# A change to a kernel

A Trainium2 kernel in Tile for eight cores. Each change is traced through the code before it is run; then its result is given, and at the end why.

## The inputs

From the reference program:

~~~python
D_MODEL = 1024
BATCH = 1
SEQ = 256
DEPTH = 2
N_MIXERS = 2
S5_GROUP = 16
S5_GROUPS = D_MODEL // S5_GROUP
S5_STATE = 64
HEAD_DIM = 64
N_HEADS = D_MODEL // HEAD_DIM
D_ATTN = N_HEADS * HEAD_DIM
DILATED_PAIRS = ((128, 1), (512, 4), (2048, 16))
N_DIL_GROUPS = len(DILATED_PAIRS)
ATTN_BLOCK = 128
N_BUCKETS = 32
MAX_DISTANCE = 2048
D_FF = ((8 * D_MODEL // 3 + 127) // 128) * 128
N_EXPERTS = 8
TOP_K = 2
D_FF_EXPERT = 7 * D_MODEL // 2
N_S5_LAYERS = (DEPTH + 1) // 2
N_ATTN_LAYERS = DEPTH // 2
DEEPNORM_ALPHA = (2 * DEPTH) ** 0.25
DEEPNORM_BETA = (8 * DEPTH) ** -0.25
LN_EPS = 1e-5
NEG_INF = -1e30
kernel_name = 'hybrid_s5_dilated_attn_moe_deepnorm'
~~~

The reference program's inputs, by name, type and shape, before any split over the cores:

~~~text
x: bfloat16 [1, 256, 1024]
s5_w_in: bfloat16 [1, 1024, 1024]
s5_a_re: bfloat16 [1, 64, 64]
s5_a_im: bfloat16 [1, 64, 64]
s5_log_dt: bfloat16 [1, 64]
s5_b_re: bfloat16 [1, 64, 64, 16]
s5_b_im: bfloat16 [1, 64, 64, 16]
s5_c_re: bfloat16 [1, 64, 16, 64]
s5_c_im: bfloat16 [1, 64, 16, 64]
s5_d: bfloat16 [1, 1024]
s5_w_glu: bfloat16 [1, 1024, 2048]
attn_w_qkv: bfloat16 [1, 1024, 9216]
attn_w_o: bfloat16 [1, 1024, 1024]
rel_bias: bfloat16 [32, 16]
ffn_w1: bfloat16 [1, 1024, 2816]
ffn_w3: bfloat16 [1, 1024, 2816]
ffn_w2: bfloat16 [1, 2816, 1024]
moe_w_router: bfloat16 [1, 1024, 8]
moe_w1: bfloat16 [1, 8, 1024, 3584]
moe_w3: bfloat16 [1, 8, 1024, 3584]
moe_w2: bfloat16 [1, 8, 3584, 1024]
ln_g: bfloat16 [2, 2, 1024]
ln_b: bfloat16 [2, 2, 1024]
~~~

## The kernel

This version passes the check below. Parts that the changes do not touch are left out, as marked.

~~~python
import math
import numpy as np
import ml_dtypes
import concourse.bass as bass
from concourse import mybir
bf = mybir.dt.bfloat16
f32 = mybir.dt.float32
i32 = mybir.dt.int32
DepSync = mybir.DependencyClass.Sync
DepReason = mybir.DependencyReason.DATA
DependencyInfo = mybir.DependencyInfo
ACT = mybir.ActivationFunctionType
ALU = mybir.AluOpType
AX = mybir.AxisListType
ALPHA = 4 ** 0.25
EPS = 1e-5
NEG = -1e30
DIL = (1, 4, 16)
def input_shard_spec():
    A = ("core_a", "core_b", "hbm")
    B = ("core_a", "core_b")
    return {
# ... lines 23 to 41 left out
def _bucket(d):
    d = np.maximum(d, 0)
    large = 16 + (np.log(np.maximum(d, 1) / 16) / math.log(2048 / 16) * 16).astype(np.int64)
    large = np.minimum(large, 31)
    return np.where(d < 16, d, large).astype(np.int32)
def _consts():
    p = np.arange(128)
    ident = np.eye(128)
# ... lines 50 to 65 left out
def _onehot():
    m = np.arange(384)
    d = 255 - m
    oh = np.zeros((33, 3, 384))
    for g, dil in enumerate(DIL):
        ok = (d >= 0) & (d % dil == 0)
        if dil == 1:
            ok &= d <= 128
        b = _bucket(np.maximum(d, 0))
        oh[b[ok], g, m[ok]] = 1
        oh[32, g, ~ok] = NEG
    return oh.reshape(33, 1152).astype(ml_dtypes.bfloat16)
def kernel(tc, ins, outs):
    nc = tc.nc
    ET = mybir.EngineType
    G = [list(range(8))]
    V, SC, GP, PE = nc.vector, nc.scalar, nc.gpsimd, nc.tensor
    R1, R3, R2, RP, END = 0, 57344, 114688, 172032, 211456
    with tc.sbuf_pool(name="arena", bufs=1) as A, tc.psum_pool(name="ps", bufs=1) as PS, \
            tc.manual_schedule(engines={ET.SP, ET.PE, ET.Activation, ET.DVE}):
        off = {}
        class Region:
            def __init__(self, lo, hi):
                self.at, self.hi = lo, hi
            def __call__(self, shape, dt, name, n=1):
                off[name] = self.at
                size = (int(np.prod(shape[1:])) * (2 if dt == bf else 4) + 31) // 32 * 32
                out = []
                for i in range(n):
                    assert self.at + size <= self.hi, (name, self.at, size, self.hi)
                    out.append(A.tile(shape, dt, name="%s%d" % (name, i), offset=self.at))
                    self.at += size
                return out if n > 1 else out[0]
        def bank(name):
            return PS.tile([128, 512], f32, name=name, tag="a", bufs=3)
        def bbank(name):
            return PS.tile([128, 1024], bf, name=name, tag="a", bufs=3)
        def wide(name):
            return PS.tile([128, 1024], f32, name=name, tag="w", bufs=2)
        def exchange(dst, src, pat, kind):
            with tc.collective(replica_groups=G, shared_outs=[dst], sems=1) as cc:
                (r,) = cc.sems
                n = cc.remote_dma_broadcast_einops(dst, src, remote_sem=r, **{kind: pat})
                cc.wait_inc(r, n, acquire=[dst])
        def ag(dst, src):
            exchange(dst, src, "R p f -> S p R f", "repeat")
        def ag_rows(dst, src):
            exchange(dst, src, "R a b d -> S (R a) b d", "repeat")
        def a2a(dst, src):
            exchange(dst, src, "R p S c -> S p R c", "rearrange")
        chain = []
        def load(out, in_, depth=4):
            i = nc.sync.dma_start(out=out, in_=in_)
            if len(chain) >= depth:
                tc.add_manual_dep(i.ins, chain[-depth].ins.name, DependencyInfo(DepSync, DepReason))
            chain.append(i)
        flat_ = lambda t: t[:].rearrange("p k t -> p (k t)")
        def stt(out, a, s, b, op0=ALU.mult, op1=ALU.add):
            V.scalar_tensor_tensor(out, a, s, b, op0, op1)
        S1, S3, S2, SP_ = Region(R1, R3), Region(R3, R2), Region(R2, RP), Region(RP, END)
        pid_s = nc.sync.partition_id()
# ... lines 127 to 133 left out
        SC.dma_start(out=a4[:, 0], in_=ins["s5_a_re"][0].rearrange("(j g) p -> (g p) j", j=4))
# ... lines 135 to 141 left out
        ident, iota = cst[:, 0:128], cst[:, 128:384]
# ... lines 143 to 173 left out
        def warm(n):
            scratch = PS.tile([128, 512], f32, name="scratch", tag="d", bufs=1)
            for _ in range(n):
                PE.matmul(scratch[:, 0:384], ident, cst[:, 0:384], start=True, stop=True)
        MAGIC = 12582912.0
        T = lambda n: S1([128, 4], f32, n)
# ... lines 180 to 183 left out
        TB = S3([128, 4, 3, 256], bf, "TB")
# ... lines 185 to 188 left out
        BT = S3([128, 8, 128], bf, "BT")
        CT = S3([128, 4, 128], bf, "CT")
        CN = S3([128, 4, 128], bf, "CN")
# ... lines 192 to 197 left out
        def table_ops(j):
            return [lambda: V.tensor_scalar(rt[j][:], iota, fr[:, j:j + 1], None, ALU.mult),
                    lambda: V.tensor_scalar(rk[j][:], rt[j][:], MAGIC, -MAGIC, ALU.add, ALU.add),
                    lambda: V.tensor_sub(rt[j][:], rt[j][:], rk[j][:])]
        def table_act(j):
            SC.activation(rk[j][:], rt[j][:], ACT.Abs)
            SC.activation(TB[:, j, 2], rt[j][:], ACT.Sin, scale=2 * math.pi)
            SC.activation(TB[:, j, 1], rk[j][:], ACT.Sin, scale=-2 * math.pi, bias=hpi[:])
            SC.activation(TB[:, j, 0], rt[j][:], ACT.Sin, scale=-2 * math.pi)
        def window(j):
            t = TB[:, j, 0]
            return bass.AP(tensor=t.tensor, offset=t.offset, ap=[list(t.ap[0]), [256, 2], [256, 2], [1, 256]])
        def xhalf(a):
            px = bbank("px")
            for k in range(8):
                PE.transpose(px[:, k * 128:(k + 1) * 128], xin[a][:, k * 128:(k + 1) * 128], ident)
            SC.copy(xT[:, :, a * 128:(a + 1) * 128], px[:].rearrange("p (k t) -> p k t", k=8))
        SC.preload_act_table_set("natural_log_exp_and_others")
        SC.activation(dt[:], l4[:], ACT.Exp)
# ... lines 217 to 227 left out
        to = [o for j in range(4) for o in table_ops(j)]
# ... lines 229 to 236 left out
        qib = qi[:].unsqueeze(2).to_broadcast([128, 4, 16])
        qo = [lambda: V.tensor_mul(s2[:], sh1[:], sh1[:]),
              lambda: V.tensor_mul(abi[:], mag[:], sn1[:]),
              lambda: V.tensor_scalar(cs[:], s2[:], -2.0, 1.0, ALU.mult, ALU.add),
              lambda: V.tensor_mul(t4[:], abi[:], lim),
              lambda: V.tensor_mul(abr[:], mag[:], cs[:]),
              lambda: V.tensor_mul(t2[:], abi[:], lre[:]),
              lambda: stt(t3[:], abr[:], -1.0, lre[:], ALU.add, ALU.mult),
              lambda: stt(t1[:], abr[:], -1.0, lim, ALU.add, ALU.mult),
              lambda: V.tensor_add(qr[:], t3[:], t4[:]),
              lambda: V.tensor_sub(qi[:], t2[:], t1[:]),
              lambda: V.tensor_mul(qr[:], qr[:], den[:]),
              lambda: V.tensor_mul(qi[:], qi[:], den[:]),
              lambda: V.tensor_mul(b1[0][:], bri[:, 0], qrb),
              lambda: V.tensor_mul(b1[1][:], bri[:, 1], qib),
              lambda: V.tensor_mul(b1[2][:], bri[:, 1], qrb),
              lambda: V.tensor_mul(b1[3][:], bri[:, 0], qib),
              lambda: V.tensor_sub(bb[:, 0], b1[0][:], b1[1][:]),
              lambda: V.tensor_add(bb[:, 1], b1[2][:], b1[3][:])]
        to[3]()
        for i in range(9):
# ... lines 258 to 261 left out
        for c in range(2):
            for eng, j0 in ((V, 0), (GP, 2)):
                eng.tensor_mul(bblk[:, c, j0:j0 + 2], bb[:, c, j0:j0 + 2].unsqueeze(2).to_broadcast([128, 2, 8, 16]),
                               mskb[:, j0:j0 + 2].unsqueeze(3).to_broadcast([128, 2, 8, 16]))
        for o in to[9:]:
            o()
        V.tensor_copy(dskf[:], dsk[:])
        V.tensor_scalar(dd[:], ident, dskf[:], None, ALU.mult)
        for c in range(2):
            GP.tensor_mul(cblk[:, c], cri[:, c].unsqueeze(1).to_broadcast([128, 8, 64]),
                          mskc.unsqueeze(2).to_broadcast([128, 8, 64]))
        pu = wide("pu")
        for k in range(8):
            PE.matmul(pu[:, 0:256], win[:, k], xT[:, k], start=(k == 0), stop=(k == 7))
        SC.copy(uT[:], pu[:, 0:256])
        table_act(1)
        pb1 = bbank("pb1")
        for i in range(8):
            PE.transpose(pb1[:, i * 128:(i + 1) * 128], bblk[:, i % 2, i // 2].rearrange("p g c -> p (g c)"), ident)
        for c in range(2):
            V.tensor_copy(BT[:, c * 4:c * 4 + 4].rearrange("p a b -> p (a b)"), pb1[:, c * 512:(c + 1) * 512])
        py = wide("py")
        bu = S3([128, 2, 256], bf, "bu", 4)
        M = S3([128, 2, 2, 256], bf, "M", 2)
        g_ = S3([128, 2, 256], bf, "g_", 4)
        P_ = S3([128, 2, 2, 256], bf, "P_", 4)
        def bu_mm(j):
            pj = bank("pj")
            PE.matmul(pj[:, 0:256], BT[:, 2 * j], uT[:], start=True, stop=True)
            PE.matmul(pj[:, 256:512], BT[:, 2 * j + 1], uT[:], start=True, stop=True)
            SC.copy(bu[j][:].rearrange("p a b -> p (a b)"), pj[:])
        pvs = {}
        def pre(j):
            V.tensor_mul(M[j % 2][:], window(j), bu[j][:].unsqueeze(1).to_broadcast([128, 2, 2, 256]))
            pvs[j] = bank("pv")
            for x_ in range(2):
                PE.matmul(pvs[j][:], ident, M[j % 2][:, :, x_], start=(x_ == 0), stop=(x_ == 1))
        def scan(j):
            mb_ = mag[:, j:j + 1].to_broadcast([128, 256])
            for o in range(2):
                V.tensor_tensor_scan(g_[j][:, o], mb_, pvs[j][:, o * 256:(o + 1) * 256], 0.0, ALU.mult, ALU.add)
        def post(j):
            (V if j >= 3 else GP).tensor_mul(P_[j][:], window(j), g_[j][:].unsqueeze(1).to_broadcast([128, 2, 2, 256]))
        def cmm(j):
            for o, w_ in ((0, CT), (1, CN)):
                for x_ in range(2):
                    PE.matmul(py[:, 0:256], w_[:, j], P_[j][:, o, x_], start=False, stop=(j == 3 and o == 1 and x_ == 1))
        bu_mm(0)
        bu_mm(1)
        pre(0)
        pt = bbank("pt_ln")
        PE.transpose(pt[:, 0:64], lnrow[:], ident[0:64, 0:64])
        lnf = SP_([128, 2, 4, 8], f32, "lnf")
        bv = S1([2, 1152], bf, "bv")
        pb = wide("pbias")
        pbs = (pb[0:2, 0:384], pb[0:2, 512:896], PS.tile([128, 512], f32, name="pbc", tag="d", bufs=1)[0:2, 0:384])
        for g in range(3):
            PE.matmul(pbs[g], rb[:], oh[:, g * 384:(g + 1) * 384], start=True, stop=True)
        table_act(2)
        SC.copy(lnf[:].rearrange("p a b c -> p (a b c)"), pt[:, 0:64])
        bu_mm(2)
        pre(1)
        scan(0)
        post(0)
        bu_mm(3)
        table_act(3)
        scan(1)
        post(1)
        pre(2)
        pre(3)
        pc1 = bbank("pc1")
        for i in range(8):
            PE.transpose(pc1[:, i * 128:(i + 1) * 128], cblk[:, i // 4, (i % 4) * 2:(i % 4) * 2 + 2].rearrange("p g c -> p (g c)"), ident)
        SC.copy(CT[:].rearrange("p b c -> p (b c)"), pc1[:, 0:512])
        SC.activation(CN[:].rearrange("p b c -> p (b c)"), pc1[:, 512:1024], ACT.Copy, scale=-1.0)
        for g in range(3):
            SC.copy(bv[:, g * 384:(g + 1) * 384], pbs[g])
        SC.preload_act_table_set("gelu_apprx_tanh_and_others")
        PE.matmul(py[:, 0:256], dd[:], uT[:], start=True, stop=False)
        scan(2)
        post(2)
        cmm(0)
        cmm(1)
        warm(6)
        scan(3)
        post(3)
        cmm(2)
        cmm(3)
        gT = S3([128, 256], bf, "gT")
        SC.activation(gT[:], py[:, 0:256], ACT.Gelu_apprx_tanh)
        XT = SP_([128, 8, 256], bf, "XT", 2)
        gA = XT[0]
        ag(gA[:], gT[:])
        SC.preload_act_table_set("silu_and_others")
        res0 = SP_([128, 8, 32], bf, "res0")
        V.tensor_copy(res0[:], xT[:, :, bass.ds(pid_v * 32, 32)])
        bscr = nc.dram_tensor("bscr", [2, 3, 384], bf)
        bm = SP_([128, 6, 256], bf, "bm")
        wglu = S3([128, 8, 256], bf, "wglu")
        load(wglu[:], ins["s5_w_glu"][0].rearrange("(k p) c -> p k c", p=128))
        wqkv = S2([128, 8, 9, 128], bf, "wqkv")
        wo = S2([128, 1024], bf, "wo")
        qz = S2([128, 3, 2, 256], bf, "qz")
        kT = S2([128, 3, 256], bf, "kT")
        vz = S2([128, 2, 3, 2, 128], bf, "vz")
        pp = S2([128, 768], bf, "pp", 2)
        pT = S2([128, 6, 128], bf, "pT", 2)
        dg = S2([128, 128], bf, "dg", 4)
        oT = S2([128, 256], bf, "oT")
        assert S2.at <= R2 + 37376
        F2 = Region(R2 + 37376, RP)
        fw1 = F2([128, 8, 352], bf, "fw1")
        fw3 = F2([128, 8, 352], bf, "fw3")
        fw2 = F2([128, 3, 1024], bf, "fw2")
        hid = F2([128, 3, 256], bf, "hid")
        fsl = F2([128, 256], bf, "fsl")
        x2c = Region(R2 + 37376, RP)([128, 8, 256], bf, "x2c")
        for k in (0, 4):
            load(fw1[:, k:k + 4], ins["ffn_w1"][0, k * 128:(k + 4) * 128].rearrange("(k p) f -> p k f", p=128))
        for k in (0, 4):
            load(fw3[:, k:k + 4], ins["ffn_w3"][0, k * 128:(k + 4) * 128].rearrange("(k p) f -> p k f", p=128))
        load(fw2[:, 0:2], ins["ffn_w2"][0, 0:256].rearrange("(k p) f -> p k f", p=128))
        load(fw2[0:96, 2], ins["ffn_w2"][0, 256:352])
        wq = ins["attn_w_qkv"][0].rearrange("(k p) (i c) -> p k i c", p=128, i=9)
        for i in range(9):
            load(wqkv[:, :, i, :], wq[:, :, i, bass.ds(pid_s * 128, 128)])
            if i == 5:
                nc.sync.dma_start(out=bscr[:].rearrange("h g m -> h (g m)"), in_=bv[:])
        load(wo[:], ins["attn_w_o"][0])
        bsrc = bscr[0, 0]
        nc.sync.dma_start(out=bm[:], in_=bass.AP(tensor=bsrc.tensor, offset=bsrc.offset, ap=[[1, 128], [384, 6], [1, 256]]))
        w2 = {}
        def load_w2s(which):
            for i in which:
                w2[i] = Region(R2 + i * 7168, RP)([128, 7, 512], bf, "w2_%d_" % i)
                load_w2(i, w2[i])
        def load_w(w_, nm):
            for e in range(2):
                for k in range(8):
                    for c in range(2):
                        load(w_[e][k][:, c * 896:(c + 1) * 896], ins[nm][0, e, k * 128:(k + 1) * 128, c * 896:(c + 1) * 896])
        def load_w2(i, w):
            h, e, q = i // 4, i // 2 % 2, i % 2
            v = ins["moe_w2"][0, e, :, h * 512:(h + 1) * 512].rearrange("(f p) d -> p f d", p=128)
            for f0, f1 in ((0, 2), (2, 4), (4, 6), (6, 7)):
                load(w[:, f0:f1], v[:, q * 7 + f0:q * 7 + f1])
        W1R = Region(R1, R3)
        w1 = [W1R([128, 1792], bf, "w1_%d_" % e, 8) for e in range(2)]
        load_w(w1, "moe_w1")
        warm(26)
        vgs = S3([128, 8, 64], bf, "vgs")
        for i in range(2):
            pg = bank("pg")
            for k in range(8):
                PE.matmul(pg[:, 0:256], wglu[:, k, i * 128:(i + 1) * 128], gA[:, k], start=(k == 0), stop=(k == 7))
            (V.tensor_copy if i else SC.copy)(vgs[:, :, i * 32:(i + 1) * 32], pg[:, 0:256].rearrange("p (s t) -> p s t", s=8))
        vgr = S3([128, 8, 64], bf, "vgr")
        sv = S3([128, 8, 32], f32, "sv")
        V.tensor_scalar(sv[:], res0[:], ALPHA, None, ALU.mult)
        a2a(vgr[:], vgs[:])
        warm(20)
        th = S3([128, 4, 64], f32, "th")
        SC.activation(th[:], vgr[:, 4:8], ACT.Tanh, scale=0.5)
# ... lines 425 to 428 left out
        zz = SP_([128, 8, 64], bf, "zz")
        ob = SP_([128, 8, 32], bf, "ob", 2)
        rs = SP_([128, 3, 32], f32, "rs")
        V.tensor_scalar(flat_(hb), vgr[:, 0:4].rearrange("p a c -> p (a c)"), 0.5, None, ALU.mult)
        stt(flat_(hb), flat_(th), 1.0, flat_(hb), ALU.add, ALU.mult)
        V.tensor_add(flat_(z), flat_(hb), flat_(sv))
        W3R = Region(R3, R2)
        w3 = [W3R([128, 1792], bf, "w3_%d_" % e, 8) for e in range(2)]
        load_w(w3, "moe_w3")
        res = SP_([128, 8, 32], f32, "res")
        def layer_norm(idx, o, wn=0):
            SC.activation(zz[:, :, 32:64], z[:], ACT.Square)
            V.tensor_copy(zz[:, :, 0:32], z[:])
            pm = bank("pm")
            for k in range(8):
                PE.matmul(pm[:, 0:64], onesm[:], zz[:, k], start=(k == 0), stop=(k == 7))
            warm(wn)
            SC.activation(rs[:, 0], pm[:, 0:32], ACT.Square)
            V.tensor_sub(zc[:], z[:], pm[:, 0:32].unsqueeze(1).to_broadcast([128, 8, 32]))
            stt(rs[:, 1], pm[:, 32:64], EPS, rs[:, 0], ALU.add, ALU.subtract)
            SC.activation(rs[:, 2], rs[:, 1], ACT.Ln, bias=epsv[:])
            SC.activation(rs[:, 2], rs[:, 2], ACT.Exp, scale=-0.5)
            V.tensor_mul(zc[:], zc[:], lnf[:, 0, idx].unsqueeze(2).to_broadcast([128, 8, 32]))
            V.tensor_mul(zc[:], zc[:], rs[:, 2].unsqueeze(1).to_broadcast([128, 8, 32]))
            V.tensor_add(o[:], zc[:], lnf[:, 1, idx].unsqueeze(2).to_broadcast([128, 8, 32]))
            if idx < 3:
                GP.tensor_add(res[:], zc[:], lnf[:, 1, idx].unsqueeze(2).to_broadcast([128, 8, 32]))
        flat = lambda t: t[:].rearrange("p k t -> p (k t)")
        layer_norm(0, ob[0], 30)
        x1T = XT[1]
        ag(x1T[:], flat(ob[0]))
        SC.preload_act_table_set("silu_and_others")
        def kslice(t, k):
            return t[:, :, k * 32:(k + 1) * 32]
        RED = SP_.at
        part = SP_([128, 8, 8, 32], bf, "part")
        got = SP_([128, 8, 256], bf, "got")
        def reduce_to_owner(mk, res, two=None):
            pks = []
            if two:
                pks = [(kp, bank("pk")) for kp in range(3)]
                for pk in pks:
                    two([pk], (0, 1))
            for kp in range(4):
# ... lines 473 to 475 left out
                elif two:
                    pk = bank("pk")
                    two([(kp, pk)], (0, 1, 2))
                else:
                    pk = bank("pk")
                    for i in range(2):
                        mk(kp * 2 + i, pk[:, i * 256:(i + 1) * 256])
                (V.tensor_copy if kp % 2 else SC.copy)(
                    part[:, :, kp * 2:kp * 2 + 2, :], pk[:].rearrange("p (k s t) -> p s k t", k=2, s=8))
            a2a(got[:], part[:].rearrange("p s k t -> p s (k t)"))
            warm(14)
            pr = bank("pr")
            for s in range(8):
                PE.matmul(pr[:, 0:256], ident, got[:, s], start=(s == 0), stop=(s == 7))
            stt(flat(z), flat(res), ALPHA, pr[:, 0:256])
        for f in range(3):
            n = 128 if f < 2 else 96
            ph = bank("ph")
            for c, w_ in enumerate((fw1, fw3)):
                for k in range(8):
                    PE.matmul(ph[0:n, c * 256:(c + 1) * 256], w_[:, k, f * 128:f * 128 + n], kslice(x1T, k), start=(k == 0), stop=(k == 7))
            SC.activation(fsl[0:n], ph[0:n, 0:256], ACT.Silu)
            V.tensor_mul(hid[0:n, f], fsl[0:n], ph[0:n, 256:512])
        SC.preload_act_table_set("natural_log_exp_and_others")
        def ffn2(pks, fs):
            for kp, pk in pks:
                for i in range(2):
                    k = kp * 2 + i
                    for f in fs:
                        n = 128 if f < 2 else 96
                        PE.matmul(pk[:, i * 256:(i + 1) * 256], fw2[0:n, f, k * 128:(k + 1) * 128], hid[0:n, f], start=(i == 0 and f == 0), stop=(i == 1 and f == 2))
        reduce_to_owner(None, res, ffn2)
        layer_norm(1, ob[1], 30)
        x2T = XT[0]
        ag(x2T[:], flat(ob[1]))
        GP.memset(qz[:], 0.0)
        GP.memset(vz[:], 0.0)
        V.tensor_copy(x2c[:].rearrange("p k (r t) -> p r k t", r=8), x2T[:].rearrange("p r (k t) -> p r k t", k=8))
        for g in range(3):
            pq = bank("pq")
            for c in range(2):
                for k in range(8):
                    PE.matmul(pq[:, c * 256:(c + 1) * 256], wqkv[:, k, g * 3 + c], kslice(x2T, k), start=(k == 0), stop=(k == 7))
            SC.activation(qz[0:64, g, 0], pq[0:64, 0:256], ACT.Copy, scale=0.125)
            SC.activation(qz[64:128, g, 1], pq[64:128, 0:256], ACT.Copy, scale=0.125)
            V.tensor_copy(kT[:, g], pq[:, 256:512])
        pp = pp + Region(R2 + 41472, R2 + 43008)([128, 384], bf, "ppb", 2)
        pT = pT + Region(R2 + 43008, RP)([128, 3, 128], bf, "pTb", 2)
        mx = SP_([128, 4], f32, "mx")
        sm = SP_([128, 4], f32, "sm")
        units = [(1, 0), (1, 1), (0, 0), (0, 1)]
        psc = {}
        for u, (qt, h) in enumerate(units):
            nk = 128 * (qt + 1)
            psc[u] = wide("psc") if qt else bank("psc")
            for g in range(3):
                o = psc[u][:, g * nk:(g + 1) * nk]
                PE.matmul(o, qz[:, g, h, qt * 128:(qt + 1) * 128], kT[:, g, 0:nk], start=True, stop=False)
                PE.matmul(o, anti, bm[:, h * 3 + g, 256 - nk:256], start=False, stop=True)
            V.tensor_reduce(mx[:, u:u + 1], psc[u][:, 0:3 * nk], AX.X, ALU.max, negate=True)
            SC.activation(pp[u][:, 0:3 * nk], psc[u][:, 0:3 * nk], ACT.Exp, bias=mx[:, u:u + 1], accum_out=sm[:, u:u + 1])
        for a in range(2):
            pvv = PS.tile([128, 512], f32, name="pvv", tag="d", bufs=1) if a == 0 else bank("pvv")
            for k in range(8):
                PE.matmul(pvv[:, 0:384], x2c[:, k, a * 128:(a + 1) * 128], wqkv[:, k, 2::3, :], start=(k == 0), stop=(k == 7))
            pv4 = pvv[:, 0:384].rearrange("p (g h c) -> p g h c", g=3, h=2)
            for u in (2 * a, 2 * a + 1):
                V.reciprocal(sm[:, u:u + 1], sm[:, u:u + 1])
                V.tensor_scalar(dg[u][:], ident, sm[:, u:u + 1], None, ALU.mult)
            V.tensor_copy(vz[:, a, :, 0, 0:64], pv4[:, :, 0])
            (V.tensor_copy if a == 0 else SC.copy)(vz[:, a, :, 1, 64:128], pv4[:, :, 1])
        po = PS.tile([128, 512], f32, name="po", tag="d", bufs=1)
        def attend(u):
            qt, h = units[u]
            ptp = wide("ptp") if qt else bank("ptp")
            for b0 in range(qt + 1):
                for b in range(3):
                    PE.matmul(ptp[:, b0 * 512 + b * 128:b0 * 512 + (b + 1) * 128], pp[u][:, (b0 * 3 + b) * 128:(b0 * 3 + b + 1) * 128], dg[u][:], start=True, stop=True)
                (V.tensor_copy if b0 else SC.copy)(pT[u][:, b0 * 3:b0 * 3 + 3].rearrange("p a b -> p (a b)"), ptp[:, b0 * 512:b0 * 512 + 384])
        def pv(u):
            qt, h = units[u]
            nb = 3 * (qt + 1)
            for b in range(nb):
                g, kt = b // (qt + 1), b % (qt + 1)
                PE.matmul(po[:, qt * 128:(qt + 1) * 128], vz[:, kt, g, h], pT[u][:, b], start=(h == 0 and b == 0), stop=(h == 1 and b == nb - 1))
        for u in range(4):
            attend(u)
        for u in range(4):
# ... lines 564 to 566 left out
        def wo_mm(k, o):
            PE.matmul(o, wo[:, k * 128:(k + 1) * 128], oT[:], start=True, stop=True)
        reduce_to_owner(wo_mm, res)
        load_w2s((0, 1, 2, 3, 4))
        x3o = ob[0]
        layer_norm(2, x3o)
        SC.preload_act_table_set("silu_and_others")
        pl = bank("pl")
        for b in range(2):
            for k in range(8):
# ... lines 577 to 583 left out
        s12 = SP_([16, 2], f32, "s12")
        SC.copy(lg[:].rearrange("p b e -> p (b e)"), pl[0:16, 0:16])
        for b in range(2):
            V.max(t8[:, b], pl[0:16, b * 8:b * 8 + 8])
# ... lines 588 to 597 left out
        V.tensor_scalar(rk8[:], rk8[:], 1.5, 0.5, ALU.is_lt, ALU.mult)
        gs = SP_([16, 2, 8], f32, "gs")
        stt(gs[:], gl[:], 1.0, rk8[:], ALU.add, ALU.mult)
        MP = Region(RED, SP_.hi)
        xg = MP([128, 2, 8, 256], bf, "xg")
        assert MP.at <= SP_.at
        gAll = SP_([128, 2, 8], f32, "gAll")
        xt3 = Region(off["XT"], off["XT"] + 4096)([16, 2, 1024], bf, "xt3")
        for b in range(2):
            px = bbank("px3")
            for k in range(8):
                PE.transpose(px[0:16, k * 128:(k + 1) * 128], x3o[:, k, b::2], ident)
            (V.tensor_copy if b else SC.copy)(xt3[:, b], px[0:16])
        x3 = SP_([128, 2, 1024], bf, "x3")
        print("SP", SP_.at, END)
        with tc.collective(replica_groups=G, shared_outs=[gAll[:], x3[:]], sems=2) as cc:
            rows = "R a b d -> S (R a) b d"
            n1 = cc.remote_dma_broadcast_einops(x3[:], xt3[:], remote_sem=cc.sems[1], repeat=rows)
            n0 = cc.remote_dma_broadcast_einops(gAll[:], gs[:], remote_sem=cc.sems[0], repeat=rows)
            cc.wait_inc(cc.sems[0], n0, acquire=[gAll[:]])
            cc.wait_inc(cc.sems[1], n1, acquire=[x3[:]])
        warm(20)
        mp = [bank("mp%d" % i) for i in range(3)]
        for i in range(3):
            V.memset(mp[i][:], 0.0)
        XR = Region(off["XT"], off["XT"] + 8192)
        act0 = XR([128, 14, 256], bf, "act0")
        act1 = Region(R1, R3)([128, 14, 256], bf, "act1")
        gt = SP_([128, 2, 2], f32, "gt")
        own2 = gAll[:, :, bass.ds((pid_v // 2) * 2, 2)]
        sel = SP_([128, 2, 2], f32, "sel")
        selb = SP_([128, 2, 2], bf, "selb")
        V.tensor_scalar(selb[:], own2, 0.0, None, ALU.is_gt)
        V.tensor_scalar(sel[:], own2, 0.0, None, ALU.is_gt)
        V.tensor_copy(gt[:], own2)
        ppos = wide("ppos")
        PE.matmul(ppos[:, 4:6], onesb[:], selb[:, 0], start=True, stop=False)
        PE.matmul(ppos[:, 4:6], onesb[:], selb[:, 1], start=False, stop=True)
        PE.matmul(ppos[:, 0:2], tri, selb[:, 0], start=True, stop=True)
        PE.matmul(ppos[:, 2:4], tri, selb[:, 1], start=True, stop=False)
        PE.matmul(ppos[:, 2:4], onesb[:], selb[:, 0], start=False, stop=True)
        cnt = SP_([1, 8], i32, "cnt")
        V.tensor_scalar(cnt[:, 0:2], ppos[0:1, 4:6], 1.0, None, ALU.max)
        pos = SP_([128, 2, 2], f32, "pos")
        V.tensor_copy(pos[:].rearrange("p a b -> p (a b)"), ppos[:, 0:4])
        S = Region(off["bm"], off["bm"] + 3072)([128, 2, 2, 256], bf, "S")
        Sg = SP_([128, 2, 2, 256], bf, "Sg")
        for e in range(2):
            for b in range(2):
                V.tensor_scalar(S[:, b, e], iota, pos[:, b, e:e + 1], sel[:, b, e:e + 1], ALU.is_equal, ALU.mult)
        def shapes(eng):
            out = []
            for i in range(2):
                n = eng.value_load(cnt[0:1, i:i + 1], min_val=1, max_val=256)
                big = (n - 1) // 128
                rows = []
                for j, shape in enumerate(([(1, n)], [(1, n), (256, 4)], [(1, big * 127 + 1)], [(1, big * 255 + 1)])):
                    r = eng.shape_register(3 + 4 * i + j)
                    eng.move_shape([r], [shape])
                    rows.append(r)
                out.append(rows)
            return out
        pn, an, vn = shapes(PE), shapes(SC), shapes(V)
        def dyn(ap, r):
            return ap.shape_from_register(r)
        for e in range(2):
            for kh in range(2):
                p_ = wide("pgx")
                for k4 in range(4):
                    k = kh * 4 + k4
                    for b in range(2):
                        PE.matmul(dyn(p_[:, k4 * 256:(k4 + 1) * 256], pn[e][0]), x3[:, b, k * 128:(k + 1) * 128], dyn(S[:, b, e], pn[e][0]), start=(b == 0), stop=(b == 1))
                dst = xg[:, e, kh * 4:kh * 4 + 4]
                src = p_[:].rearrange("p (k n) -> p k n", k=4)
                if kh:
                    V.tensor_copy(dyn(dst, vn[e][1]), dyn(src, vn[e][1]))
                else:
                    SC.activation(dyn(dst, an[e][1]), dyn(src, an[e][1]), ACT.Copy)
        for e in range(2):
            for b in range(2):
                V.tensor_scalar(Sg[:, b, e], iota, pos[:, b, e:e + 1], gt[:, b, e:e + 1], ALU.is_equal, ALU.mult)
        sl = Region(off["z"], off["z"] + 2048)([128, 256], f32, "sl", 2)
        for i in range(2):
            GP.memset(sl[i][:], 0.0)
        acts = (act0, act1)
        it = 0
        sgT = SP_([128, 2, 2, 256], bf, "sgT")
        for e in range(2):
            for f in range(14):
                p_ = mp[it % 3]
                for c, w_ in enumerate((w1, w3)):
                    for k in range(8):
                        PE.matmul(dyn(p_[:, c * 256:(c + 1) * 256], pn[e][0]), w_[e][k][:, f * 128:(f + 1) * 128], dyn(xg[:, e, k], pn[e][0]), start=(k == 0), stop=(k == 7))
                SC.activation(dyn(sl[it % 2][:], an[e][0]), dyn(p_[:, 0:256], an[e][0]), ACT.Silu)
                V.tensor_mul(acts[e][:, f], sl[it % 2][:], p_[:, 256:512])
                it += 1
                if it == 4:
                    pst = PS.tile([128, 2, 2, 2, 128], bf, name="pst", tag="w", bufs=2)
                    for b in range(2):
                        for ee in range(2):
                            for c in range(2):
                                PE.transpose(pst[:, b, ee, c], Sg[:, b, ee, c * 128:(c + 1) * 128], ident)
                if it in (6, 8):
                    b = it // 2 - 3
                    V.tensor_copy(sgT[:].rearrange("s e c (p b) -> s (e c) p b", b=2)[:, :, :, b], pst[:, b].rearrange("s e c p -> s (e c) p"))
        SC.preload_act_table_set("natural_log_exp_and_others")
        Y = Region(R1 + 7168, R1 + 28672)
        yT = Y([128, 2, 256], bf, "yT", 2)
        ys = Y([128, 2, 2, 128], bf, "ys", 2)
        partm = Y([128, 8, 4, 32], bf, "partm", 2)
        gotm = Y([128, 8, 128], bf, "gotm", 2)
        fin = Y([32, 1024], bf, "fin")
        fo = Region(R3, R3 + 28672)([32, 8, 1024], bf, "fo")
        for t in yT + ys:
            GP.memset(t[:], 0.0)
        pys = {}
        def y_mm(kb):
            h, c = kb // 4, kb % 4
            pys[kb] = bank("pyb")
            for e in range(2):
                for f in range(14):
                    PE.matmul(dyn(pys[kb][:, e * 256:(e + 1) * 256], pn[e][0]), w2[h * 4 + e * 2 + f // 7][:, f % 7, c * 128:(c + 1) * 128], dyn(acts[e][:, f], pn[e][0]), start=(f == 0), stop=(f == 13))
            y = yT[kb % 2]
            SC.activation(dyn(y[:, 0], an[0][0]), dyn(pys[kb][:, 0:256], an[0][0]), ACT.Copy)
            V.tensor_copy(dyn(y[:, 1], vn[1][0]), dyn(pys[kb][:, 256:512], vn[1][0]))
        def y_out(kb):
            h, c = kb // 4, kb % 4
            y, s_ = yT[kb % 2], ys[kb % 2]
            p_ = wide("pyt")
            pt_ = p_[:, 0:512].rearrange("p (e c d) -> p e c d", e=2, c=2)
            for e in range(2):
                PE.matmul(pt_[:, e, 0], y[:, e, 0:128], ident, start=True, stop=True)
                PE.matmul(dyn(pt_[:, e, 1], pn[e][2]), y[:, e, 128:256], dyn(ident, pn[e][2]), start=True, stop=True)
            V.tensor_copy(s_[:, :, 0], pt_[:, :, 0])
            SC.activation(dyn(s_[:, 0, 1], an[0][2]), dyn(pt_[:, 0, 1], an[0][2]), ACT.Copy)
            SC.activation(dyn(s_[:, 1, 1], an[1][2]), dyn(pt_[:, 1, 1], an[1][2]), ACT.Copy)
        def y_comb(kb):
            h, c = kb // 4, kb % 4
            s_ = ys[kb % 2]
            pc = bank("pc2")
            PE.matmul(pc[:, 0:256], s_[:, 0, 0], sgT[:, 0, 0], start=True, stop=False)
            for e in range(2):
                PE.matmul(dyn(pc[:, 0:256], pn[e][3]), s_[:, e, 1], dyn(sgT[:, e, 1], pn[e][3]), start=False, stop=False)
            PE.matmul(pc[:, 0:256], s_[:, 1, 0], sgT[:, 1, 0], start=False, stop=True)
            (SC.copy if kb % 2 else V.tensor_copy)(partm[h][:, :, c, :], pc[:, 0:256].rearrange("p (s t) -> p s t", s=8))
        pr = None
        for i in range(10):
            if i < 8:
                y_mm(i)
            if 1 <= i < 9:
                y_out(i - 1)
            if i >= 2:
                y_comb(i - 2)
            if i == 5 or i == 9:
                h = i // 9
                a2a(gotm[h][:], partm[h][:].rearrange("p s k t -> p s (k t)"))
        pr = bank("prm")
        for h in range(2):
            for s in range(8):
                PE.matmul(pr[:, h * 128:(h + 1) * 128], ident, gotm[h][:, s], start=(s == 0), stop=(s == 7))
        z2 = Y([128, 8, 32], f32, "z2")
        stt(z2[:].rearrange("p k t -> p (k t)"), flat(res), ALPHA, pr[:, 0:256])
        z, zc = z2, Y([128, 8, 32], f32, "zc2")
        layer_norm(3, ob[1])
        pf = bbank("pf")
        for k in range(8):
            PE.transpose(pf[0:32, k * 128:(k + 1) * 128], ob[1][:, k], ident)
        V.tensor_copy(fin[:, 0:512], pf[0:32, 0:512])
        SC.copy(fin[:, 512:1024], pf[0:32, 512:1024])
        ag(fo[:], fin[:])
        nc.sync.dma_start(out=outs[0][0].rearrange("(r p) d -> p r d", p=32), in_=fo[:])
~~~

## The check

Each version is built for the chip and then run in the instruction-level simulator with its race detector on. The run must end, and the outputs must be finite and agree with the reference within bounds. A version can fail by a data race, a semaphore race, a deadlock, NaN or inf, wrong values, a read of memory that it has not written, or a refusal by the build. The simulator fills memory that was never written with NaN and refuses most reads of bytes that still belong to an earlier tile. Tile gives a tile its slot at its first write; tiles of one tag take their slots in the order in which the code first writes them, while other ready work may be reordered; a deadlock over slots is found when the kernel is built.

## Change 1, to the kernel above

~~~diff
--- before.py
+++ after.py
@@ -314,21 +314,24 @@
         lnf = SP_([128, 2, 4, 8], f32, "lnf")
         bv = S1([2, 1152], bf, "bv")
         pb = wide("pbias")
-        pbs = (pb[0:2, 0:384], pb[0:2, 512:896], PS.tile([128, 512], f32, name="pbc", tag="d", bufs=1)[0:2, 0:384])
+        pbs = (pb[0:2, 0:384], pb[0:2, 512:896], py[0:2, 512:896])
         for g in range(3):
             PE.matmul(pbs[g], rb[:], oh[:, g * 384:(g + 1) * 384], start=True, stop=True)
         table_act(2)
         SC.copy(lnf[:].rearrange("p a b c -> p (a b c)"), pt[:, 0:64])
         bu_mm(2)
         pre(1)
+        warm(4)
         scan(0)
         post(0)
         bu_mm(3)
+        warm(5)
         table_act(3)
         scan(1)
         post(1)
         pre(2)
         pre(3)
+        warm(2)
         pc1 = bbank("pc1")
         for i in range(8):
             PE.transpose(pc1[:, i * 128:(i + 1) * 128], cblk[:, i // 4, (i % 4) * 2:(i % 4) * 2 + 2].rearrange("p g c -> p (g c)"), ident)
@@ -342,7 +345,6 @@
         post(2)
         cmm(0)
         cmm(1)
-        warm(6)
         scan(3)
         post(3)
         cmm(2)
@@ -358,7 +360,8 @@
         bscr = nc.dram_tensor("bscr", [2, 3, 384], bf)
         bm = SP_([128, 6, 256], bf, "bm")
         wglu = S3([128, 8, 256], bf, "wglu")
-        load(wglu[:], ins["s5_w_glu"][0].rearrange("(k p) c -> p k c", p=128))
+        for k in (0, 4):
+            load(wglu[:, k:k + 4], ins["s5_w_glu"][0, k * 128:(k + 4) * 128].rearrange("(k p) c -> p k c", p=128))
         wqkv = S2([128, 8, 9, 128], bf, "wqkv")
         wo = S2([128, 1024], bf, "wo")
         qz = S2([128, 3, 2, 256], bf, "qz")
@@ -376,15 +379,17 @@
         hid = F2([128, 3, 256], bf, "hid")
         fsl = F2([128, 256], bf, "fsl")
         x2c = Region(R2 + 37376, RP)([128, 8, 256], bf, "x2c")
-        for k in (0, 4):
-            load(fw1[:, k:k + 4], ins["ffn_w1"][0, k * 128:(k + 4) * 128].rearrange("(k p) f -> p k f", p=128))
-        for k in (0, 4):
-            load(fw3[:, k:k + 4], ins["ffn_w3"][0, k * 128:(k + 4) * 128].rearrange("(k p) f -> p k f", p=128))
-        load(fw2[:, 0:2], ins["ffn_w2"][0, 0:256].rearrange("(k p) f -> p k f", p=128))
+        for k in range(0, 8, 2):
+            load(fw1[:, k:k + 2], ins["ffn_w1"][0, k * 128:(k + 2) * 128].rearrange("(k p) f -> p k f", p=128))
+        for k in range(0, 8, 2):
+            load(fw3[:, k:k + 2], ins["ffn_w3"][0, k * 128:(k + 2) * 128].rearrange("(k p) f -> p k f", p=128))
+        for k in range(2):
+            load(fw2[:, k], ins["ffn_w2"][0, k * 128:(k + 1) * 128])
         load(fw2[0:96, 2], ins["ffn_w2"][0, 256:352])
         wq = ins["attn_w_qkv"][0].rearrange("(k p) (i c) -> p k i c", p=128, i=9)
         for i in range(9):
-            load(wqkv[:, :, i, :], wq[:, :, i, bass.ds(pid_s * 128, 128)])
+            for k in (0, 4):
+                load(wqkv[:, k:k + 4, i, :], wq[:, k:k + 4, i, bass.ds(pid_s * 128, 128)])
             if i == 5:
                 nc.sync.dma_start(out=bscr[:].rearrange("h g m -> h (g m)"), in_=bv[:])
         load(wo[:], ins["attn_w_o"][0])
@@ -547,11 +552,11 @@
         po = PS.tile([128, 512], f32, name="po", tag="d", bufs=1)
         def attend(u):
             qt, h = units[u]
-            ptp = wide("ptp") if qt else bank("ptp")
             for b0 in range(qt + 1):
+                ptp = wide("ptp") if (u, b0) in ((1, 1), (2, 0)) else bank("ptp")
                 for b in range(3):
-                    PE.matmul(ptp[:, b0 * 512 + b * 128:b0 * 512 + (b + 1) * 128], pp[u][:, (b0 * 3 + b) * 128:(b0 * 3 + b + 1) * 128], dg[u][:], start=True, stop=True)
-                (V.tensor_copy if b0 else SC.copy)(pT[u][:, b0 * 3:b0 * 3 + 3].rearrange("p a b -> p (a b)"), ptp[:, b0 * 512:b0 * 512 + 384])
+                    PE.matmul(ptp[:, b * 128:(b + 1) * 128], pp[u][:, (b0 * 3 + b) * 128:(b0 * 3 + b + 1) * 128], dg[u][:], start=True, stop=True)
+                (V.tensor_copy if b0 else SC.copy)(pT[u][:, b0 * 3:b0 * 3 + 3].rearrange("p a b -> p (a b)"), ptp[:, 0:384])
         def pv(u):
             qt, h = units[u]
             nb = 3 * (qt + 1)
@@ -607,13 +612,13 @@
             px = bbank("px3")
             for k in range(8):
                 PE.transpose(px[0:16, k * 128:(k + 1) * 128], x3o[:, k, b::2], ident)
-            (V.tensor_copy if b else SC.copy)(xt3[:, b], px[0:16])
+            SC.copy(xt3[:, b], px[0:16])
         x3 = SP_([128, 2, 1024], bf, "x3")
         print("SP", SP_.at, END)
         with tc.collective(replica_groups=G, shared_outs=[gAll[:], x3[:]], sems=2) as cc:
             rows = "R a b d -> S (R a) b d"
+            n0 = cc.remote_dma_broadcast_einops(gAll[:], gs[:], remote_sem=cc.sems[0], repeat=rows)
             n1 = cc.remote_dma_broadcast_einops(x3[:], xt3[:], remote_sem=cc.sems[1], repeat=rows)
-            n0 = cc.remote_dma_broadcast_einops(gAll[:], gs[:], remote_sem=cc.sems[0], repeat=rows)
             cc.wait_inc(cc.sems[0], n0, acquire=[gAll[:]])
             cc.wait_inc(cc.sems[1], n1, acquire=[x3[:]])
         warm(20)
@@ -645,19 +650,19 @@
         for e in range(2):
             for b in range(2):
                 V.tensor_scalar(S[:, b, e], iota, pos[:, b, e:e + 1], sel[:, b, e:e + 1], ALU.is_equal, ALU.mult)
-        def shapes(eng):
-            out = []
-            for i in range(2):
-                n = eng.value_load(cnt[0:1, i:i + 1], min_val=1, max_val=256)
-                big = (n - 1) // 128
-                rows = []
-                for j, shape in enumerate(([(1, n)], [(1, n), (256, 4)], [(1, big * 127 + 1)], [(1, big * 255 + 1)])):
-                    r = eng.shape_register(3 + 4 * i + j)
-                    eng.move_shape([r], [shape])
-                    rows.append(r)
-                out.append(rows)
-            return out
-        pn, an, vn = shapes(PE), shapes(SC), shapes(V)
+        def counts(eng):
+            return [eng.value_load(cnt[0:1, i:i + 1], min_val=1, max_val=256) for i in range(2)]
+        def shapes(eng, ns, kind, fn):
+            regs = [eng.shape_register(3 + 2 * kind + i) for i in range(2)]
+            eng.move_shape(regs, [fn(n) for n in ns])
+            return regs
+        one = lambda n: [(1, n)]
+        four = lambda n: [(1, n), (256, 4)]
+        rows_ = lambda n: [(1, (n - 1) // 128 * 127 + 1)]
+        toks_ = lambda n: [(1, (n - 1) // 128 * 255 + 1)]
+        nP, nA, nV = counts(PE), counts(SC), counts(V)
+        pn = shapes(PE, nP, 0, one)
+        an4, vn4 = shapes(SC, nA, 1, four), shapes(V, nV, 1, four)
         def dyn(ap, r):
             return ap.shape_from_register(r)
         for e in range(2):
@@ -666,16 +671,18 @@
                 for k4 in range(4):
                     k = kh * 4 + k4
                     for b in range(2):
-                        PE.matmul(dyn(p_[:, k4 * 256:(k4 + 1) * 256], pn[e][0]), x3[:, b, k * 128:(k + 1) * 128], dyn(S[:, b, e], pn[e][0]), start=(b == 0), stop=(b == 1))
+                        PE.matmul(dyn(p_[:, k4 * 256:(k4 + 1) * 256], pn[e]), x3[:, b, k * 128:(k + 1) * 128], dyn(S[:, b, e], pn[e]), start=(b == 0), stop=(b == 1))
                 dst = xg[:, e, kh * 4:kh * 4 + 4]
                 src = p_[:].rearrange("p (k n) -> p k n", k=4)
                 if kh:
-                    V.tensor_copy(dyn(dst, vn[e][1]), dyn(src, vn[e][1]))
+                    V.tensor_copy(dyn(dst, vn4[e]), dyn(src, vn4[e]))
                 else:
-                    SC.activation(dyn(dst, an[e][1]), dyn(src, an[e][1]), ACT.Copy)
+                    SC.activation(dyn(dst, an4[e]), dyn(src, an4[e]), ACT.Copy)
         for e in range(2):
             for b in range(2):
                 V.tensor_scalar(Sg[:, b, e], iota, pos[:, b, e:e + 1], gt[:, b, e:e + 1], ALU.is_equal, ALU.mult)
+        an, vn = shapes(SC, nA, 0, one), shapes(V, nV, 0, one)
+        anr = shapes(SC, nA, 2, rows_)
         sl = Region(off["z"], off["z"] + 2048)([128, 256], f32, "sl", 2)
         for i in range(2):
             GP.memset(sl[i][:], 0.0)
@@ -687,10 +694,12 @@
                 p_ = mp[it % 3]
                 for c, w_ in enumerate((w1, w3)):
                     for k in range(8):
-                        PE.matmul(dyn(p_[:, c * 256:(c + 1) * 256], pn[e][0]), w_[e][k][:, f * 128:(f + 1) * 128], dyn(xg[:, e, k], pn[e][0]), start=(k == 0), stop=(k == 7))
-                SC.activation(dyn(sl[it % 2][:], an[e][0]), dyn(p_[:, 0:256], an[e][0]), ACT.Silu)
+                        PE.matmul(dyn(p_[:, c * 256:(c + 1) * 256], pn[e]), w_[e][k][:, f * 128:(f + 1) * 128], dyn(xg[:, e, k], pn[e]), start=(k == 0), stop=(k == 7))
+                SC.activation(dyn(sl[it % 2][:], an[e]), dyn(p_[:, 0:256], an[e]), ACT.Silu)
                 V.tensor_mul(acts[e][:, f], sl[it % 2][:], p_[:, 256:512])
                 it += 1
+                if it == 2:
+                    pnr, pnt = shapes(PE, nP, 1, rows_), shapes(PE, nP, 2, toks_)
                 if it == 4:
                     pst = PS.tile([128, 2, 2, 2, 128], bf, name="pst", tag="w", bufs=2)
                     for b in range(2):
@@ -706,8 +715,6 @@
         ys = Y([128, 2, 2, 128], bf, "ys", 2)
         partm = Y([128, 8, 4, 32], bf, "partm", 2)
         gotm = Y([128, 8, 128], bf, "gotm", 2)
-        fin = Y([32, 1024], bf, "fin")
-        fo = Region(R3, R3 + 28672)([32, 8, 1024], bf, "fo")
         for t in yT + ys:
             GP.memset(t[:], 0.0)
         pys = {}
@@ -716,10 +723,10 @@
             pys[kb] = bank("pyb")
             for e in range(2):
                 for f in range(14):
-                    PE.matmul(dyn(pys[kb][:, e * 256:(e + 1) * 256], pn[e][0]), w2[h * 4 + e * 2 + f // 7][:, f % 7, c * 128:(c + 1) * 128], dyn(acts[e][:, f], pn[e][0]), start=(f == 0), stop=(f == 13))
+                    PE.matmul(dyn(pys[kb][:, e * 256:(e + 1) * 256], pn[e]), w2[h * 4 + e * 2 + f // 7][:, f % 7, c * 128:(c + 1) * 128], dyn(acts[e][:, f], pn[e]), start=(f == 0), stop=(f == 13))
             y = yT[kb % 2]
-            SC.activation(dyn(y[:, 0], an[0][0]), dyn(pys[kb][:, 0:256], an[0][0]), ACT.Copy)
-            V.tensor_copy(dyn(y[:, 1], vn[1][0]), dyn(pys[kb][:, 256:512], vn[1][0]))
+            SC.activation(dyn(y[:, 0], an[0]), dyn(pys[kb][:, 0:256], an[0]), ACT.Copy)
+            V.tensor_copy(dyn(y[:, 1], vn[1]), dyn(pys[kb][:, 256:512], vn[1]))
         def y_out(kb):
             h, c = kb // 4, kb % 4
             y, s_ = yT[kb % 2], ys[kb % 2]
@@ -727,17 +734,17 @@
             pt_ = p_[:, 0:512].rearrange("p (e c d) -> p e c d", e=2, c=2)
             for e in range(2):
                 PE.matmul(pt_[:, e, 0], y[:, e, 0:128], ident, start=True, stop=True)
-                PE.matmul(dyn(pt_[:, e, 1], pn[e][2]), y[:, e, 128:256], dyn(ident, pn[e][2]), start=True, stop=True)
+                PE.matmul(dyn(pt_[:, e, 1], pnr[e]), y[:, e, 128:256], dyn(ident, pnr[e]), start=True, stop=True)
             V.tensor_copy(s_[:, :, 0], pt_[:, :, 0])
-            SC.activation(dyn(s_[:, 0, 1], an[0][2]), dyn(pt_[:, 0, 1], an[0][2]), ACT.Copy)
-            SC.activation(dyn(s_[:, 1, 1], an[1][2]), dyn(pt_[:, 1, 1], an[1][2]), ACT.Copy)
+            SC.activation(dyn(s_[:, 0, 1], anr[0]), dyn(pt_[:, 0, 1], anr[0]), ACT.Copy)
+            SC.activation(dyn(s_[:, 1, 1], anr[1]), dyn(pt_[:, 1, 1], anr[1]), ACT.Copy)
         def y_comb(kb):
             h, c = kb // 4, kb % 4
             s_ = ys[kb % 2]
             pc = bank("pc2")
             PE.matmul(pc[:, 0:256], s_[:, 0, 0], sgT[:, 0, 0], start=True, stop=False)
             for e in range(2):
-                PE.matmul(dyn(pc[:, 0:256], pn[e][3]), s_[:, e, 1], dyn(sgT[:, e, 1], pn[e][3]), start=False, stop=False)
+                PE.matmul(dyn(pc[:, 0:256], pnt[e]), s_[:, e, 1], dyn(sgT[:, e, 1], pnt[e]), start=False, stop=False)
             PE.matmul(pc[:, 0:256], s_[:, 1, 0], sgT[:, 1, 0], start=False, stop=True)
             (SC.copy if kb % 2 else V.tensor_copy)(partm[h][:, :, c, :], pc[:, 0:256].rearrange("p (s t) -> p s t", s=8))
         pr = None
@@ -759,10 +766,17 @@
         stt(z2[:].rearrange("p k t -> p (k t)"), flat(res), ALPHA, pr[:, 0:256])
         z, zc = z2, Y([128, 8, 32], f32, "zc2")
         layer_norm(3, ob[1])
-        pf = bbank("pf")
-        for k in range(8):
-            PE.transpose(pf[0:32, k * 128:(k + 1) * 128], ob[1][:, k], ident)
-        V.tensor_copy(fin[:, 0:512], pf[0:32, 0:512])
-        SC.copy(fin[:, 512:1024], pf[0:32, 512:1024])
-        ag(fo[:], fin[:])
-        nc.sync.dma_start(out=outs[0][0].rearrange("(r p) d -> p r d", p=32), in_=fo[:])
+        fin = Y([32, 512], bf, "fin", 2)
+        fo = Region(R3, R3 + 28672)([32, 8, 512], bf, "fo", 2)
+        with tc.collective(replica_groups=G, shared_outs=[fo[0][:], fo[1][:]], sems=2) as cc:
+            ns = []
+            for h in range(2):
+                pf = bbank("pf")
+                for k in range(4):
+                    PE.transpose(pf[0:32, k * 128:(k + 1) * 128], ob[1][:, h * 4 + k], ident)
+                (V.tensor_copy if h else SC.copy)(fin[h][:], pf[0:32, 0:512])
+                ns.append(cc.remote_dma_broadcast_einops(fo[h][:], fin[h][:], remote_sem=cc.sems[h], repeat="R p f -> S p R f"))
+            for h in range(2):
+                cc.wait_inc(cc.sems[h], ns[h], acquire=[fo[h][:]])
+        for h in range(2):
+            nc.sync.dma_start(out=outs[0][0, :, h * 512:(h + 1) * 512].rearrange("(r p) d -> p r d", p=32), in_=fo[h][:])
~~~

### Trace

1. The diff, hunk by hunk.
   - `pbs[2]` moves from a tag "d" tile to `py[0:2, 512:896]` (tag "w").
   - `warm(4)`, `warm(5)` and `warm(2)` are added and `warm(6)` is removed (tag "d", PE).
   - The loads of `wglu`, `fw1`, `fw3`, `fw2` and `wqkv` are split.
   - `attend` takes one `ptp` per `b0`, from tag "a" or "w".
   - `xt3` copy b=1 moves from V to SC.
   - The `gAll` broadcast is issued before the `x3` one.
   - Shape registers are regrouped by kind: `pn`, `an`, `vn`, `an4`, `vn4`, `anr`, `pnr`, `pnt`.
   - `fin` and `fo` are halved, allocated later, and sent in one collective with two semaphores.

2. `py` as bias scratch. `wide` is [128, 1024] f32, 4 KiB, two banks. Columns 512:896 start at byte 2048, the second bank, and end at 3584, inside it. The accumulation in `py[:, 0:256]` is in the first bank. Could the bias matmul's `start=True` clear that group, or the reverse? On the PSUM page of the Trainium skill the clear covers one 2 KiB bank on the quadrants written, so neither touches the other. `PE.matmul(py[:, 0:256], dd[:], uT[:], start=True, stop=False)` still opens its own group before `cmm`.

3. Slot order of "w". First writes are pu, pb (g=0), then py (g=2); before, they were pu, pb, and py at the `dd` matmul. So py still takes the slot after pb, but earlier, and needs pu free. pu's reader is `SC.copy(uT[:], pu[:, 0:256])`, printed before, and the `bu_mm` calls ahead of the bias already need `uT`. No cycle arises. pb is still read by `SC.copy(bv...)`. Is there a wide request between py's first write and its last read by Gelu? None is printed, so holding py longer blocks nothing. ACT reads py's second bank for `bv` while PE may write its first: different banks, hence no collision.

4. Warm calls. Each makes a new "d" tile with bufs=1, written only by PE. `pbc` no longer occupies "d", so `warm(4)` waits on no ACT copy; had `pbc` stayed, that warm would have waited for a `bv` copy which comes later on ACT. That pairing is gone. `warm(5)` and `warm(2)` follow PE writes only. The operands `ident` and `cst[:, 0:384]` are already used by earlier transposes and tables. Later "d" users, `pvv` and `po`, are unaffected.

5. Split loads. `wglu` k=0 and k=4: source rows 0–511 and 512–1023 give [128, 4, 256]. `fw1` k=0, 2, 4, 6: the last covers rows 768–1023 into `fw1[:, 6:8]`. `fw2[:, k]` takes rows 0–127, then 128–255, and the 96-row tail is unchanged. `wqkv[:, k:k+4, i, :]` covers both halves for each of nine i. The union equals the old bytes. Each load past the fourth waits on the load four earlier in the same list, so dependencies only point backwards. The `bscr` write still needs `bv`, finished by ACT early.

6. `attend`. Which slots do the tiles take?
   - (u0,b0=0), (u0,1) and (u1,0) use "a"; (1,1) and (2,0) use "w"; (3,0) uses "a".
   - The three previous "a" tiles are psc2, psc3 and pvv of a=1. Their readers (the reductions and Exps of u=2 and u=3, the vz copies) are all before `attend` on ACT and DVE.
   - (3,0) reuses (0,0)'s slot, read by `SC.copy` to `pT[0]`, printed earlier.
   - "w" was held by psc0 and psc1, read by reductions and Exps already issued; (1,1) and (2,0) take those two.

   PE never waits on a copy printed later. Columns are now 0:384 for either b0, and the copy reads 0:384. `pT[u][:, 3:6]` still receives b0=1 and `pp[u]` block index b0*3+b is unchanged (u=0: 0–5; u=3: 0–2). `pv` indexes `pT` as before.

7. `xt3`. `SC.copy(xt3[:, b], px[0:16])` reads bf16 PSUM and writes SBUF, both legal on ScalarE. Does the n0/n1 swap change which wait meets which increment? n0 goes with `cc.sems[0]` and gAll, n1 with `cc.sems[1]` and x3; the waits keep those pairs. `gs` is fully written by the `stt` before the block. All cores run the same order.

8. Shape registers. `3 + 2*kind + i`: kind 0 gives 3, 4; kind 1 gives 5, 6; kind 2 gives 7, 8.
   - PE: 3, 4 hold n; 5, 6 rows; 7, 8 tokens.
   - ACT: 5, 6 four; 3, 4 n; 7, 8 rows.
   - DVE: 5, 6 four; 3, 4 n.

   No register is rewritten on any engine, so an in-flight reader cannot see a new value. The old code used up to 3+4+3=10, so the range is smaller. One register per two-dimensional shape was already assumed, as [(1, n), (256, 4)] sat in one index.

9. Are all uses defined before, and of the right kind? xg copies use `an4`/`vn4`; Silu and `y_mm` use `an`/`vn`, set after the Sg writes; `y_out` uses `pnr` and `anr`; `y_comb` uses `pnt`. `pnr, pnt` are set at `it == 2`, reached at e=0, f=1, long before `y_out(0)`. Values at n=1: rows 1, tokens 1; at n=129: 128 and 256, as `big*127+1` and `big*255+1` gave. `cnt` is written by V before any `value_load`. The name `rows_` does not disturb the string `rows`.

10. Y space. yT 2048, ys 2048, partm 4096 and gotm 4096 make 12288; z2 and zc2 make 14336; fin twice 1024 makes 16384, under 21504. All lie over w1[0], whose last read is in the e=0 pass; z2 and zc2 simply move down 2048. fo is 2×8192=16384 over w3[0], also dead after e=0.

11. Final collective. `ob[1][:, h*4 + k]` for k=0..3 fills `pf[0:32, 0:512]`, [32, 512], matching `fin[h]`; the broadcast gives [32, 8, 512]. Global columns h*512+k*128 match `outs[0][0, :, h*512:(h+1)*512]`. Could one half's arrival satisfy the other half's wait? `cc.sems[h]` differs per half, and each `fo[h]` is acquired by its own wait before its output DMA. PE and copies now stand between two sends; they need only local `ob[1]`, never a remote byte, so they add no wait for a peer before the second send. The two pf tiles fit in three "a" slots.

12. The left-out part of `reduce_to_owner` is not needed by a changed line. No fault was found. The riskiest new access is `py[0:2, 512:896]`, closed by the bank boundary and the early `SC.copy(uT[:], pu[:, 0:256])`; the compute inside the two-semaphore collective comes next, closed by `remote_sem=cc.sems[h]` with its own acquire. The forecast is a pass, with the remaining doubt in how the builder treats that block.

Verdict before the run: it passes the check (chance of passing: 84 in 100).

### Result

The version passed the check.

## Why change 1 passed

A near version deadlocked:

~~~text
concourse.bass_interp.DeadlockException: Deadlock detected!
Tile scratch_341 (needed by I-342, InstMatmult from kernel.py::177) is waiting for a slot of tag 'd' of pool 'ps' (bufs=1); all of that tag's slots are held by pbc_324.
If the tiles on a line above must be live at the same time, raise bufs= for their tag or give some of them another tag.
Core 0, ins I-343, InstMatmult from kernel.py::177 deadlocked waiting for instruction I-342, InstMatmult from kernel.py::177 to start in instruction I-343
Core 0, ins I-344, InstMatmult from kernel.py::177 deadlocked waiting for instruction I-343, InstMatmult from kernel.py::177 to start in instruction I-344
[cut]
~~~

From that version to this one:

~~~diff
--- before.py
+++ after.py
@@ -315,5 +315,5 @@
         bv = S1([2, 1152], bf, "bv")
         pb = wide("pbias")
-        pbs = (pb[0:2, 0:384], pb[0:2, 512:896], PS.tile([128, 512], f32, name="pbc", tag="d", bufs=1)[0:2, 0:384])
+        pbs = (pb[0:2, 0:384], pb[0:2, 512:896], py[0:2, 512:896])
         for g in range(3):
             PE.matmul(pbs[g], rb[:], oh[:, g * 384:(g + 1) * 384], start=True, stop=True)
~~~

The weakest place is the tag "d" slot, which has `bufs=1`. Change 1 prints `warm(4)` right after `pre(1)`, and each `warm` opens a new `scratch` tile in that tag.

In the near version `pbs[2]` is still the "d" tile `pbc`. Its last reader is `SC.copy(bv[:, g * 384:(g + 1) * 384], pbs[g])` at g=2. PE and ACT both keep the written order, as both are in `tc.manual_schedule(engines=...)`. On ACT that copy stands behind the `bu[3]` copy of `bu_mm(3)`, whose matmuls stand behind `warm(4)` on PE. The first warm matmul therefore waits for `pbc`, and `pbc` waits for PE.

The message names the slot side: `scratch_341` waits for tag 'd', "all of that tag's slots are held by pbc_324", with I-343 and I-344 queued behind I-342. The lines shown, which are cut, do not print the ACT side, which is read from the code.

`py[0:2, 512:896]` removes that tenant. `py` was needed anyway; those columns lie in its second 2 KiB bank, apart from the sum in `py[:, 0:256]`, and a `start=True` clears only its own bank by the PSUM page. In the kernel before the change, `pbc` was safe because the next "d" tile, `warm(6)`, came after the `bv` copies.

On a chip. No chip run of this version is shown, and a pass in the simulator leaves that open.

The trace in hindsight. The forecast was right. Step 4 decided it: it says that "had `pbc` stayed, that warm would have waited for a `bv` copy which comes later on ACT", which is the cycle behind the near version's message. Step 3 closes the other half, that `py` can take the slot of `pu` and hold it until the Gelu. The run settles for the simulator the doubt left in step 12, transposes and copies between two sends inside one collective. No step rested on left-out lines.

To carry over. When a matmul filler is added on an in-order engine and opens a tile in a one-slot tag, find that slot's current holder and check that its last reader does not stand, on its own engine, behind work that needs matmuls printed after the filler.
